# A change to a kernel

A Trainium2 kernel in raw Bass. Each change is traced through the code before it is run; then its result is given, and at the end why.

## The inputs

From the reference program:

~~~python
D_MODEL = 1024
BATCH = 1
SEQ = 256
DEPTH = 2
BLOCK = 128
NORM_EPS = 1e-6
SWA_WINDOW = 128
SWA_HEADS = 4
SWA_KV_HEADS = 2
SWA_HEAD_DIM = 64
CONV_WIDTH = 256
CONV_K = 3
MLA_HEADS = 4
MLA_Q_RANK = 256
MLA_KV_RANK = 128
MLA_NOPE_DIM = 64
MLA_ROPE_DIM = 32
MLA_V_DIM = 64
ROPE_THETA = 10000.0
SB_HEADS = 4
SB_HEAD_DIM = 64
GROUP_WIDTH = 256
N_GROUPS = 4
D_MIX = GROUP_WIDTH * N_GROUPS
A_Q = SWA_HEADS * SWA_HEAD_DIM
A_KV = SWA_KV_HEADS * SWA_HEAD_DIM
SB_W = SB_HEADS * SB_HEAD_DIM
IN_SIZES = (A_Q, A_KV, A_KV,
            CONV_WIDTH, CONV_WIDTH, CONV_WIDTH,
            MLA_Q_RANK, MLA_KV_RANK, MLA_ROPE_DIM,
            SB_W, SB_W, SB_W,
            D_MIX)
D_IN = int(sum(IN_SIZES))
SPLIT_IDX = [int(v) for v in np.cumsum(IN_SIZES)[:-1]]
N_META = 16
DN_HEADS = 4
DN_DK = 128
DN_DV = 128
DN_KEY = DN_HEADS * DN_DK
DN_VAL = DN_HEADS * DN_DV
CONV_W = 4
CHUNK = 64
SA_HEADS = 8
SA_DH = 64
SA_W = SA_HEADS * SA_DH
IDX_HEADS = 8
IDX_DH = 64
K_MAX = 256
def setup_inputs(seed=0):
    out = dict(first_inputs(seed))
    for name, value in second_inputs(seed + 1).items():
        if name != "x":
            out[name + "_2"] = value
    return out
def setup_inputs(seed=0):
    import zlib
    import numpy as np
    out = dict(_drawn_inputs(seed))
    spreads = {}
    factors = {'attn_sinks': 2.828,
     'conv_b': 4.582,
     'mla_q_norm': 2.947,
     'dn_norm_g_2': 8.0,
     'b_grp_2': 8.0,
     'b_rtr_2': 7.144}
    for name, (base, spread) in spreads.items():
        noise = np.random.default_rng([zlib.crc32(name.encode()), seed]).standard_normal(out[name].shape)
        drawn = base * np.exp(spread * noise) if base else spread * noise
        out[name] = __import__('jax').numpy.asarray(drawn.astype(out[name].dtype))
    for name, factor in factors.items():
        out[name] = (out[name] * factor).astype(out[name].dtype)
    return out
~~~

## The kernel

This version passes the check below. Parts that the changes do not touch are left out, as marked.

~~~python
from contextlib import ExitStack
import numpy as np
import concourse.bass as bass
from concourse import mybir
F32 = mybir.dt.float32
I32 = mybir.dt.int32
ALU = mybir.AluOpType
ACT = mybir.ActivationFunctionType
AX = mybir.AxisListType.X
P = 128
D = 1024
KC = D // P
SEQ = 256
META = 16
T = SEQ + META
LAYERS = 2
COL = [0, META, META + P]
ROWS = [META, P, P]
# ... lines 19 to 22 left out
MQ, MKV, MKR, SV, DV, SQ, SK, DQ, DK, CB, CC, CX, GATE = 0, 2, 3, 4, 5, 7, 9, 11, 13, 15, 17, 19, 21
# ... lines 24 to 37 left out
EXPERTS = 32
GROUPS = 4
D_EXP = 256
PAIRS = EXPERTS // 2
PER_GROUP = EXPERTS // GROUPS
PAIRS_A_GROUP = PER_GROUP // 2
# ... lines 44 to 49 stand in the diff
TOPK = 64
ROPE_CHUNKS = [IK, *range(IQ, IQ + 4)] + [chunk + 3 * c for c in range(HEAD_PAIRS) for chunk in (AQ, AK)]
ALPHA = float((2.0 * LAYERS) ** 0.25)
GROUP_ORDER = [2, 0, 1, 3]
def mixer_order_1():
    after = {3: [("latent_sums",)], 5: [("latent_q",)], 6: [("latent_k",)], 7: [("latent_v",)], 8: [("latent_rot",)],
             9: [("tokens",)], 10: [("scores", 0)], 11: [("scores", 1)], 12: [("turn", 0)], 13: [("weigh", 0), ("scores", 2)],
             14: [("turn", 1)], 15: [("weigh", 1), ("scores", 3)], 16: [("turn", 2), ("square", 0)], 17: [("weigh", 2), ("norm", 0)],
             18: [("turn", 3)], 19: [("weigh", 3), ("square", 1)], 20: [("norm", 1), ("stick_z",)],
             21: [("stick_soft",), ("conv", 0)], 22: [("conv", 1)], 23: [("stick_sums",)], 24: [("square", 2)],
             25: [("stick_probs",), ("norm", 2)], 26: [("stick_out",), ("square", 3)], 27: [("norm", 3)]}
# ... lines 61 to 74 left out
def mixer_order():
# ... lines 76 to 83 left out
        elif j in (15, 16):
# ... lines 85 to 102 left out
    for i in range(6):
        tiles = [t for t in (1, 2, 0) if i < levels(t)]
# ... lines 105 to 139 left out
    for step in order:
        if step[0] in kinds:
# ... lines 142 to 152 left out
    at = 0
# ... lines 154 to 161 left out
NP1 = _columns(P1, [("w_uq", 2 * 384), ("w_ukv", 512), ("g_post", D)])
NP2 = _columns(P2, [("br", 36), ("wr", KC * 36), ("ln1_g", D), ("ln1_b", D), ("ln2_g", D), ("ln2_b", D)])
NLEV = 7
NC_ = _columns(CONSTS, [("ident", P), ("ones", P), ("freq", 1), ("tri", P), ("upper", P), ("strict", P),
# ... lines 166 to 172 stand in the diff
        lo, hi = CONSTS[name]
        c[rows, lo:hi] = np.asarray(a, np.float32).reshape(-1, hi - lo)
    p, f = np.arange(P)[:, None], np.arange(P)[None, :]
    put("ident", p == f)
# ... lines 177 to 200 left out
    half = np.float32(10000.0) ** (-np.arange(16, dtype=np.float32) / np.float32(16))
    put("freq", np.tile(half, 8)[:, None])
    inv = np.float32(1.0) / (np.float32(10000.0) ** (np.arange(0, 64, 2, dtype=np.float32) / np.float32(64)))
    ang = (np.arange(T, dtype=np.float32)[:, None] * inv[None, :]).astype(np.float32)
    put("cos", np.tile(np.cos(ang).T, (4, 1)))
    put("sin", np.tile(np.sin(ang).T, (4, 1)))
# ... lines 207 to 214 left out
    put("caus", np.where(key <= META + p, 0.0, NEG))
    put("caus2", np.where(key <= META + P + p, 0.0, NEG))
    put("desc", np.broadcast_to(np.arange(32, 0, -1), (P, 32)))
    sel2 = np.zeros((P, 2 * P))
# ... lines 219 to 224 stand in the diff
    def __init__(self, eng, own):
        self.eng, self.own, self.n = eng, own, {}
    def __call__(self, ins, sem=None):
        sem = self.own if sem is None else sem
        ins.then_inc(sem, 1)
        self.n[sem.num] = self.n.get(sem.num, 0) + 1
        self.eng.wait_ge(sem, self.n[sem.num])
# ... lines 232 to 240 left out
        self.slot, self.landed, self.after = {}, {}, {}
        self.count, self.last = {}, {}
# ... lines 243 to 259 left out
        self.count[slot] = self.count.get(slot, 0) + 1
        self.landed[item] = 16 * self.count[slot]
        self.after[item] = self.last.get(slot)
        self.last[slot] = freed
def program(nc, A, out):
    with ExitStack() as ctx:
# ... lines 266 to 268 left out
        def sem(name):
            return ctx.enter_context(nc.semaphore(name))
# ... lines 271 to 275 left out
        res = sb("res", 3, D)
        hT = sb("hT", KC, T)
# ... lines 278 to 281 left out
        cosT = sb("cosT", SEQ)[:, :]
        sinT = sb("sinT", SEQ)[:, :]
        small = sb("small", 160)
        AR = 15136
# ... lines 286 to 291 stand in the diff
            n = int(np.prod(shape))
            v = arena[:, at:at + n]
            if len(shape) == 2:
                v = v.rearrange("p (a b) -> p a b", b=shape[1])
            if len(shape) == 3:
                v = v.rearrange("p (a b c) -> p a b c", b=shape[1], c=shape[2])
            assert at + n <= AR, at + n
            return v, at + n
        def const(name):
            lo, hi = CONSTS[name]
            return cst[:, lo:hi]
        ident, ones, tri = const("ident"), const("ones"), const("tri")
        slot_in = [sem(f"slot_in{i}") for i in range(SLOTS + MORE_SLOTS)]
        ring_used = sem("ring_used")
        up_used = sem("up_used")
        down_used = sem("down_used")
        room_free = sem("room_free")
        start_in = sem("start_in")
        start_head = sem("start_head")
        consts_in = sem("consts_in")
        meta_in = sem("meta_in")
        mixer_over = sem("mixer_over")
        mixer_go = sem("mixer_go")
# ... lines 315 to 320 stand in the diff
        xn_ready = sem("xn_ready")
        tables_vec = sem("tables_vec")
        act_tail, vec_tail = sem("act_tail"), sem("vec_tail")
        tail_projected = sem("tail_projected")
        post_rms_ready = sem("post_rms_ready")
        post_squared = sem("post_squared")
        post_added = sem("post_added")
        pre_rms_ready = sem("pre_rms_ready")
        pre_scaled = sem("pre_scaled")
# ... lines 330 to 357 left out
        names_3 = [
                 "router_order", "choice_order", "meta_copied", "router_in_turned", "router_in_copied", "choices_ready", "choice_exps_ready",
                 "routing_ready", "crowded_ready", "logits_done", "groups_chosen", "slots_counted",
                 "experts_chosen", "places_counted", "group_selected", "group_rows_done", "group_rows_copied",
                 "group_turned", "group_turned_copied", "group_places_in", "pairs_selected", "pairs_weighed",
# ... lines 363 to 373 stand in the diff
            if slot < SLOTS:
# ... lines 375 to 377 left out
        def item_in(pe, item):
            slot = items.slot[item]
            pe.wait_ge(slot_in[slot], items.landed[item])
# ... lines 381 to 464 left out
        sg, at1 = more(at1, KC, SEQ)
# ... lines 466 to 500 left out
        LG = 400
        room = 3 * LG
# ... lines 503 to 516 left out
        lg = arena[:, 0:3 * LG].rearrange("p (t n) -> p t n", n=LG)
# ... lines 518 to 535 left out
        ssq = small[:, 68:72]
# ... lines 537 to 555 stand in the diff
            return eng.value_load(flag[0:1, 0:1], min_val=0, max_val=1)
        def bc(ap, n, axis):
            shape = list(ap.shape)
            shape.insert(axis, n)
            return ap.unsqueeze(axis).broadcast_to(shape)
        JOBS1 = [("mla", 1), ("mla", 2), ("swa", 1), ("swa", 2)]
        def job_keys(job):
            t = job[1]
            first = COL[1]
            tiles = range(1, t + 1)
# ... lines 566 to 598 left out
        def tiles_of(l):
            return range(0 if l < LAYERS - 1 else 1, 3)
# ... lines 601 to 618 left out
        def pe_turn(pe, jobs, j):
            job = jobs[j]
            rows = ROWS[job[1]]
            first, _, tiles = job_keys(job)
# ... lines 623 to 716 left out
        def _(pe):
# ... lines 718 to 882 left out
            for l in range(LAYERS):
# ... lines 884 to 939 left out
                for step in steps(l):
# ... lines 941 to 1095 left out
                    elif kind == "lower":
# ... lines 1097 to 1099 left out
                        for h in range(4):
                            tr = pe.transpose(ps[0:n, by, h * n:(h + 1) * n], uT[t][0:n, h, 0:n], ident[0:n, 0:n])
# ... lines 1102 to 1165 left out
                def gather_group(g):
                    pe.wait_ge(s("group_selected"), g + 1)
                    if g:
                        pe.wait_ge(s("pair_tokens_copied"), 2 * PAIRS_A_GROUP * g)
                    for half in range(2):
                        for t in tiles:
                            n = ROWS[t]
                            mm = pe.matmul(ps[:, 2 + half, :], xsel[0:n, t, :], res[0:n, t, 512 * half:512 * half + 512],
# ... lines 1174 to 1189 stand in the diff
                pe.wait_ge(s("experts_chosen"), 1)
                for t in tiles:
                    for u in range(t0, t + 1):
# ... lines 1193 to 1228 left out
                def experts_all():
                    drain()
                    pe.wait_ge(s("all_lined"), 1)
                    for t in tiles:
                        tr = pe.transpose(ps[0:EXPERTS, 7, COL[t]:COL[t] + ROWS[t]], lg[0:ROWS[t], t, 320:352],
# ... lines 1234 to 1239 left out
                    for t in norm_order(l):
                        for d in range(KC):
# ... lines 1242 to 1245 left out
                            tr = pe.matmul(o, yacc[:, d, COL[t]:COL[t] + ROWS[t]], ident, start=True, stop=True)
# ... lines 1247 to 1259 left out
                def turn(i):
                    pe.wait_ge(s("pair_hidden_ready"), i + 1)
                    for f in range(2):
                        tr = pe.transpose(ps[:, 1, P * f:P * (f + 1)], xh[:, P * f:P * (f + 1)], ident)
                    tr.then_inc(s("pair_hidden_turned"), 1)
                def down(i):
                    w = [item_in(pe, ("down", l, i, 0, e)) for e in range(2)]
# ... lines 1267 to 1278 stand in the diff
                                mm = pe.matmul(ps[64 * e:64 * e + 64, 4 + half, :], xhT[:, f, 64 * e:64 * e + 64],
                                               w[e][:, D * f + 512 * half:D * f + 512 * half + 512],
                                               start=(f == 0), stop=(f == 1))
                        mm.then_inc(s("pair_down_done"), 1)
                def gather_pair(i):
                    q = i % PAIRS_A_GROUP
                    if q == 0:
                        pe.wait_ge(s("pairs_selected"), i // PAIRS_A_GROUP + 1)
                        pe.wait_ge(s("group_rows_copied"), 2 * (i // PAIRS_A_GROUP) + 2)
                    if i:
                        pe.wait_ge(s("pair_tokens_copied"), 2 * i)
                    for k in range(KC):
                        mm = pe.matmul(ps[:, 2 + k // 4, (k % 4) * P:(k % 4 + 1) * P], xrows[:, k * P:(k + 1) * P],
# ... lines 1292 to 1362 stand in the diff
                    experts_grouped()
# ... lines 1364 to 1370 left out
        def _(a):
# ... lines 1372 to 1392 left out
            def head_scale(t, half):
                g_pre = few_all.rearrange("p a b -> p (a b)")[:, NF + FEW1["g_pre"][0]:NF + FEW1["g_pre"][1]]
                a.wait_ge(head_turned, turned_at[1, t, half])
                for k in range(4):
                    c = 4 * half + k
                    LT(a.activation(hT[:, c, COL[t]:COL[t] + P], ps[:, head_banks(1, t)[half], P * k:P * k + P], ACT.Copy,
                                    scale=g_pre[:, c:c + 1]), head_act if k == 3 else None)
            for l in range(LAYERS):
# ... lines 1401 to 1405 left out
                for step in mixer_order_1():
# ... lines 1407 to 1436 left out
                        act_turned(a, L, JOBS1, step[1])
# ... lines 1438 to 1443 stand in the diff
                        for u, lo in ((u1, l1), (u2, l2)):
                            L(a.activation(lo, u, ACT.Abs))
                            L(a.activation(lo, lo, ACT.Exp, scale=-1.0))
# ... lines 1447 to 1495 left out
            for l in range(LAYERS):
# ... lines 1497 to 1651 left out
                for norm in range(2):
# ... lines 1653 to 1691 left out
                    t0 = tiles_of(l)[0]
# ... lines 1693 to 1700 left out
                    def expert_all(i, e):
# ... lines 1702 to 1704 left out
                        for h in range(2):
                            a.dma_start(upw[:, h, :], A["experts"][bass.ds(m + 2 * h * P, P), :])\
                                .then_inc(s("all_up_in"), 16)
                        a.dma_start(downw, A["experts"][bass.ds(m + 4 * P, P), :]).then_inc(s("all_down_in"), 16)
                        a.dma_start(cbb, comb_dram[bass.ds(i * 2 + e, 1), :].broadcast_to([P, T]))\
                            .then_inc(s("all_stored"), 16)
                        for f in range(2):
                            a.wait_ge(s("all_up_done"), n * 2 + (f + 1))
                            a.activation(e1b[:, f, :], ps[:, f, 0:T], ACT.Exp, scale=-1.0).then_inc(s("all_exps_ready"), 1)
# ... lines 1714 to 1720 stand in the diff
                            for e in range(2):
                                expert_all(i, e)
                    LP = Linked(a, s("pair_act_order"))
                    def tokens_in(i):
                        for half in range(2):
                            a.wait_ge(s("pair_gathered"), 2 * i + half + 1)
# ... lines 1727 to 1735 stand in the diff
                        if i:
                            a.wait_ge(s("pair_hidden_ready"), i)
                        LP(a.activation(xe, ps[:, 0, 0:256], ACT.Exp, scale=-1.0))
                        LP(a.activation(xe, xe, ACT.Ln, bias=ones[:, 0:1]))
                        a.activation(xe, xe, ACT.Exp, scale=-1.0).then_inc(s("pair_sigmoid_ready"), 1)
                    def hidden_in(i):
                        a.wait_ge(s("pair_hidden_turned"), i + 1)
                        a.activation(xhT, ps[:, 1, 0:2 * P].rearrange("p (f n) -> p f n", f=2), ACT.Copy)\
                            .then_inc(s("pair_hidden_copied"), 1)
                    def experts_grouped():
                        tokens_in(0)
                        for i in range(PAIRS):
# ... lines 1748 to 1751 left out
                            if i + 1 < PAIRS:
# ... lines 1753 to 1761 stand in the diff
                    with a.Else():
                        experts_all()
        @block.vector
        def _(v):
            MAGIC = 12582912.0
            C1, C2 = 6.28125, 0.0019353071795864769
            V0 = Linked(v, tables_vec)
            V0(v.memset(eps6, 1e-6))
# ... lines 1770 to 1775 stand in the diff
            V0(v.tensor_scalar(cosT, cosT, const("freq"), None, ALU.mult))
            V0(v.tensor_scalar(sinT, cosT, float(1.0 / (2.0 * np.pi)), MAGIC, ALU.mult, ALU.add))
            V0(v.tensor_scalar(sinT, sinT, -MAGIC, None, ALU.add))
# ... lines 1779 to 1789 left out
            VT = Linked(v, vec_tail)
# ... lines 1791 to 1911 left out
            for l in range(LAYERS):
# ... lines 1913 to 2115 left out
                        else:
                            V(v.tensor_copy(st, sview), s("state_ready"))
# ... lines 2118 to 2129 stand in the diff
                        v.wait_ge(*ready(0))
                        b = 4 if which == 1 else 2
                        add = ps[:, b:b + 2, :].rearrange("p a b -> p (a b)") if t else xm[0:META]
# ... lines 2133 to 2139 stand in the diff
                                              in1=prm2(f"ln{which}_g")[0:n], op0=ALU.add, op1=ALU.mult))
                def norm_scaled(t, which):
                    n = ROWS[t]
                    v.wait_ge(deviation_ready, mean_at[l, which, t])
# ... lines 2144 to 2154 left out
                tiles = tiles_of(l)
                t0 = tiles[0]
                nt = len(tiles)
                def c(i, w):
                    return lg[:, t0:, i:i + w]
# ... lines 2160 to 2175 left out
                        ins = v.tensor_scalar(xsel[0:n, t, :], const("slots")[0:n], lg[0:n, t, 384 + g:385 + g], None,
                                              ALU.is_equal)
# ... lines 2178 to 2186 left out
                for k in range(2):
                    src = 64 if k == 0 else 164
# ... lines 2189 to 2194 left out
                    if k == 0:
                        V(v.scalar_tensor_tensor(out=c(164, 32), in0=c(132, 32), scalar=NEG, in1=c(64, 32),
# ... lines 2197 to 2202 stand in the diff
                V(v.tensor_tensor(c(100, 1), c(100, 1), c(45, 1), ALU.mult))
                V(v.reciprocal(c(100, 1), c(100, 1)))
# ... lines 2205 to 2220 stand in the diff
                                         in1=mx[:, 1:2], op0=ALU.mult, op1=ALU.max))
                V(v.tensor_scalar(mx[:, 0:1], mx[:, 0:1], CROWD + 0.5, None, ALU.is_gt))
                V(v.tensor_copy(flag[:, :], mx[:, 0:1]), s("crowded_ready"))
                def expert_all(i, e):
                    n = i * 2 + e
                    for f in range(2):
                        x = e1b[:, f, :]
                        v.wait_ge(s("all_exps_ready"), n * 2 + (f + 1))
                        v.tensor_scalar(x, x, 1.0, None, ALU.add).then_inc(s("all_order"), 1)
# ... lines 2230 to 2232 left out
                        v.tensor_tensor(x, x, ps[:, f, 0:T], ALU.mult).then_inc(s("all_order"), 1)
                        v.wait_ge(s("all_order"), n * 8 + (4 * f + 3))
                        v.tensor_tensor(x, x, ps[:, 2 + f, 0:T], ALU.mult).then_inc(s("all_order"), 1)
                        v.wait_ge(s("all_order"), n * 8 + (4 * f + 4))
                        v.wait_ge(s("all_stored"), n * 16 + 32)
                        v.tensor_tensor(hid[:, f, :], x, cbb, ALU.mult).then_inc(s("all_hidden_ready"), 1)
                    for d in range(KC):
                        v.wait_ge(s("all_down_done"), n * KC + (d + 1))
                        v.tensor_tensor(yacc[:, d, :], yacc[:, d, :], ps[:, 4 + d % 4, 0:T], ALU.add)\
                            .then_inc(s("all_summed"), 1)
                    v.wait_ge(s("all_summed"), n * KC + 2 * KC)
                def experts_all():
                    v.tensor_tensor(c(320, 32), c(132, 32), c(196, 32), ALU.add).then_inc(s("all_lined"), 1)
                    v.wait_ge(s("all_turned"), 1)
                    v.memset(yacc, 0.0).then_inc(s("all_cleared"), 1)
                    v.wait_ge(s("all_cleared"), 1)
                    v.tensor_copy(combT[0:EXPERTS], ps[0:EXPERTS, 7, 0:T]).then_inc(s("all_copied"), 1)
                    v.sem_inc(s("all_summed"), KC)
# ... lines 2251 to 2270 stand in the diff
                    v.tensor_tensor(xh, xh, ps[:, 0, 256:512], ALU.mult).then_inc(s("pair_hidden_ready"), 1)
                def rows_out(i):
                    for half in range(2):
# ... lines 2274 to 2303 stand in the diff
                    experts_grouped()
# ... lines 2305 to 2319 left out
        def _(g):
            def clear(over, n, names_of, go):
                g.wait_ge(over, 3 * n)
# ... lines 2323 to 2328 stand in the diff
                G = Linked(g, s("pool_order"))
                levl = const("lev_l").rearrange("p (i m) -> p i m", m=P)
                for step in order:
# ... lines 2332 to 2341 left out
                    G(g.tensor_tensor(lS[t][0:n, :, 0:n], lT[t][0:n, :, 0:n], bc(levl[0:n, i, 0:n], 4, 1), ALU.mult),
# ... lines 2343 to 2348 stand in the diff
    a1 = np.cumsum([0, 256, 128, 128, 256, 256, 256, 256, 128, 32, 256, 256, 256, 1024])
    r = [np.arange(a1[i], a1[i + 1]) for i in range(13)]
# ... lines 2351 to 2359 left out
    def items(w, cols):
        n = len(cols) // 256
        w = w[:, :, cols].reshape(LAYERS, KC, P, n, 2, P)
        return np.ascontiguousarray(w.transpose(0, 3, 2, 4, 1, 5)).reshape(LAYERS * n * P, 2 * D)
# ... lines 2364 to 2409 left out
~~~

## The check

Each version is built for the chip and then run in the instruction-level simulator with its race detector on. The run must end, and the outputs must be finite and agree with the reference within bounds. A version can fail by a data race, a semaphore race, a deadlock, NaN or inf, wrong values, a read of memory that it has not written, or a refusal by the build. The simulator fills memory that was never written with NaN and refuses most reads of bytes that still belong to an earlier tile.

## Change 1, to the kernel above

~~~diff
--- before.py
+++ after.py
@@ -44,6 +44,8 @@
 GROUP_SLOTS = P
 EXPERT_SLOTS = GROUP_SLOTS // 2
 CROWD = GROUP_SLOTS
+NO_ROW = 4096
+SENT = EXPERTS // 2 - PER_GROUP // 2
 ITEMS_MIX2 = ITEMS_P2 + ITEMS_WO
 PAIR_ITEMS = 6
 ITEMS_MOE = PAIR_ITEMS * PAIRS
@@ -166,7 +168,7 @@
                         ("swa_mask", 2 * P), ("mla_mask", 2 * P), ("lev_u", NLEV * P), ("lev_l", NLEV * P),
                         ("rot", P), ("rot96", 32), ("cos", T), ("sin", T),
                         ("sel", 4 * P), ("selb", 4 * P), ("caus", T), ("caus2", T), ("desc", 32), ("sel2", 2 * P),
-                        ("slots", GROUP_SLOTS)])
+                        ("slots", GROUP_SLOTS), ("row_codes", 6)])
 def constants():
     c = np.zeros((P, NC_), np.float32)
     def put(name, a, rows=slice(None)):
@@ -219,6 +221,8 @@
     sel2[0, :P] = 1.0
     sel2[1, P:] = 1.0
     put("sel2", sel2)
+    codes = [NO_ROW - (COL[t] + T * r + np.arange(P)) for t in range(3) for r in range(2)]
+    put("row_codes", np.stack(codes, 1))
     put("slots", np.broadcast_to(np.arange(1, GROUP_SLOTS + 1), (P, GROUP_SLOTS)))
     return c
 class Linked:
@@ -286,6 +290,7 @@
         arena = sb("arena", AR)
         posi = ctx.enter_context(nc.sbuf_tensor("posi", [P, SEQ], I32))
         ps = ctx.enter_context(nc.psum_tensor("ps", [P, 8, 512], F32))
+        chosen = [nc.dram_tensor(f"chosen_{l}", (2 * T, D), F32, kind="Internal").ap() for l in range(LAYERS)]
         comb_dram = nc.dram_tensor("comb_dram", (EXPERTS, T), F32, kind="Internal").ap()
         items = Ring()
         def more(at, *shape):
@@ -315,6 +320,7 @@
         experts_over = sem("experts_over")
         experts_go = sem("experts_go")
         out_done = sem("out_done")
+        zeros_out = sem("zeros_out")
         seen = sem("seen")
         layer_seen = sem("layer_seen")
         tables_done = sem("tables_done")
@@ -363,11 +369,16 @@
                  "pairs_turned", "pairs_turned_copied", "pair_gathered", "pair_tokens_copied", "pair_sigmoid_ready",
                  "pair_hidden_ready", "pair_hidden_turned", "pair_hidden_copied", "pair_down_done",
                  "pair_rows_copied", "pair_summed", "pair_act_order", "pair_vec_order",
-                 "group_sums_copied", "experts_back",
-                 "all_lined", "all_turned", "all_cleared", "all_copied", "all_stored", "all_order", "all_up_in", "all_down_in",
-                 "all_up_done", "all_exps_ready", "all_hidden_ready", "all_down_done", "all_summed"]
+                 "group_sums_copied", "experts_back", "slot_codes_done", "slot_codes_read", "rows_sent_0", "rows_sent_1",
+                 "chosen_in",
+                 "all_lined", "all_copied", "all_summed"]
+        in_place_of = {"all_turned": "pair_gathered", "all_cleared": "pair_sigmoid_ready", "all_stored": "pair_tokens_copied",
+                       "all_order": "pair_hidden_ready", "all_up_in": "pair_hidden_turned", "all_down_in": "pair_hidden_copied",
+                       "all_up_done": "pair_down_done", "all_exps_ready": "pair_summed", "all_hidden_ready": "pairs_turned",
+                       "all_down_done": "pairs_turned_copied"}
         S = {n: lsem(n) for n in names + names_2 + names_3}
         S |= {n: S[other] for n, other in zip(names_1, names_2)}
+        S |= {n: S[other] for n, other in in_place_of.items()}
         def s(n):
             return S[n]
         def place_of(slot):
@@ -537,19 +548,25 @@
         wi = small[:, 72:96]
         elast = small[:, 96:108]
         ecol = small[:, 108:120]
-        xy, ax = more(room, GROUPS, D)
-        xselT, ax = more(ax, GROUPS, T)
+        xy, ax = more(room, D)
+        xselT, ax = more(ax, T)
         xsel, ax = more(ax, 3, P)
         xrows, ax = more(ax, D)
-        xplaces, ax = more(ax, 2 * PER_GROUP)
+        xplaces, ax = more(ax, 3 * PER_GROUP)
         psel, ax = more(ax, PER_GROUP, EXPERT_SLOTS)
         pselw, ax = more(ax, PER_GROUP, EXPERT_SLOTS)
-        pselT, ax = more(ax, 2, PAIRS_A_GROUP, P)
+        pselT, ax = more(ax, PAIRS_A_GROUP, P)
         xg, ax = more(ax, KC, P)
         xe, ax = more(ax, 256)
         xh, ax = more(ax, 256)
         xhT, ax = more(ax, 2, P)
-        xo, ax = more(ax, D)
+        xo, ax = more(ax, 2, D)
+        slot_weights, ax = more(ax, 2, PAIRS_A_GROUP)
+        slot_rows = posi[:, 0:2 * PAIRS_A_GROUP].rearrange("p (a b) -> p a b", a=2)
+        late_rows, al = more(AR - 4 * D, 2, 2, D)
+        assert ax <= AR - 4 * D
+        chosen_rows = [late_rows[:, 0], hT.rearrange("p k n -> p (k n)")[:, 0:2 * D].rearrange("p (r d) -> p r d", r=2),
+                       late_rows[:, 1]]
         flag = ctx.enter_context(nc.sbuf_tensor("flag", [P, 1], I32))
         def branch(eng):
             eng.wait_ge(s("crowded_ready"), 1)
@@ -1174,16 +1191,20 @@
                                            start=(t == t0), stop=(t == 2))
                         mm.then_inc(s("group_rows_done"), 1)
                 def turn_group(g):
-                    for t in tiles:
-                        n = ROWS[t]
-                        tr = pe.transpose(ps[:, 4, COL[t]:COL[t] + n], xsel[0:n, t, :], ident[0:n, 0:n])
-                    tr.then_inc(s("group_turned"), 1)
+                    if g:
+                        pe.wait_ge(s("pair_rows_copied"), 2 * (PAIRS_A_GROUP * g - 2))
+                    if g == GROUPS - 1:
+                        for t in tiles:
+                            n = ROWS[t]
+                            tr = pe.transpose(ps[:, 4, COL[t]:COL[t] + n], xsel[0:n, t, :], ident[0:n, 0:n])
+                        tr.then_inc(s("group_turned"), 1)
                     if g == 0:
                         pe.wait_ge(s("routing_ready"), 1)
                     for t in tiles:
                         n = ROWS[t]
-                        mm = pe.matmul(ps[:, 5, 0:2 * PER_GROUP], xsel[0:n, t, :],
-                                       lg[0:n, t, 256 + 2 * PER_GROUP * g:256 + 2 * PER_GROUP * (g + 1)],
+                        mm = pe.matmul(ps[:, 5, 0:3 * PER_GROUP], xsel[0:n, t, :],
+                                       lg[0:n, t, 256:352].rearrange("p (w e) -> p w e", w=3)
+                                       [:, :, PER_GROUP * g:PER_GROUP * (g + 1)],
                                        start=(t == t0), stop=(t == 2))
                     mm.then_inc(s("group_places_in"), 1)
                 gather_group(0)
@@ -1267,12 +1288,11 @@
                     pe.wait_ge(s("pair_hidden_copied"), i + 1)
                     if i:
                         pe.wait_ge(s("pair_rows_copied"), 2 * i)
-                    else:
+                    if i % PAIRS_A_GROUP == 2 and i + 2 < PAIRS:
+                        pe.wait_ge(s("pairs_selected"), i // PAIRS_A_GROUP + 2)
+                    if i == SENT - 2:
                         pe.wait_ge(s("group_turned_copied"), 1)
                         pe.wait_ge(s("pairs_turned_copied"), 1)
-                    if i % PAIRS_A_GROUP == 2:
-                        pe.wait_ge(s("group_turned_copied"), i // PAIRS_A_GROUP + 2 if i + 2 < PAIRS else GROUPS)
-                        pe.wait_ge(s("pairs_turned_copied"), i // PAIRS_A_GROUP + 2 if i + 2 < PAIRS else GROUPS)
                     for half in range(2):
                         for f in range(2):
                             for e in range(2):
@@ -1292,71 +1312,71 @@
                                        psel[:, 2 * q:2 * q + 2, :], start=True, stop=True)
                         if k % 4 == 3:
                             mm.then_inc(s("pair_gathered"), 1)
-                def turn_pairs(g):
-                    pe.wait_ge(s("pairs_weighed"), g + 1)
+                def slot_codes(g):
+                    pe.wait_ge(s("pairs_selected"), g + 1)
                     if g:
-                        pe.wait_ge(s("pair_rows_copied"), 2 * (PAIRS_A_GROUP * g - 2))
+                        pe.wait_ge(s("slot_codes_read"), g)
+                    both = xplaces[:, PER_GROUP:3 * PER_GROUP].rearrange("p (w e) -> p w e", w=2)
+                    for q in range(PAIRS_A_GROUP):
+                        mm = pe.matmul(ps[:, 6, 4 * q:4 * q + 4], psel[:, 2 * q:2 * q + 2, :],
+                                       both[:, :, 2 * q:2 * q + 2], start=True, stop=True)
+                    mm.then_inc(s("slot_codes_done"), 1)
+                def turn_pairs():
+                    pe.wait_ge(s("pairs_weighed"), 1)
+                    pe.wait_ge(s("pair_rows_copied"), 2 * (SENT - 2))
                     for q in range(PAIRS_A_GROUP):
                         tr = pe.transpose(ps[:, 5, P * q:P * (q + 1)], pselw[:, 2 * q:2 * q + 2, :], ident)
                     tr.then_inc(s("pairs_turned"), 1)
                 def add_up(i):
-                    g, q = i // PAIRS_A_GROUP, i % PAIRS_A_GROUP
+                    q = i - SENT
                     if q == 0:
-                        pe.wait_ge(s("pairs_turned_copied"), g + 1)
-                        if g:
-                            pe.wait_ge(s("group_sums_copied"), g)
+                        pe.wait_ge(s("slot_codes_read"), GROUPS - 1)
                     for half in range(2):
                         pe.wait_ge(s("pair_rows_copied"), 2 * i + half + 1)
-                        mm = pe.matmul(ps[:, 6 + half, :], pselT[:, g % 2, q, :], xo[:, 512 * half:512 * half + 512],
+                        mm = pe.matmul(ps[:, 6 + half, :], pselT[:, q, :], xo[:, i % 2, 512 * half:512 * half + 512],
                                        start=(q == 0), stop=(q == PAIRS_A_GROUP - 1))
-                    mm.then_inc(s("pair_summed"), 1)
+                        if i == PAIRS - 1:
+                            mm.then_inc(s("pair_summed"), 1)
                 def experts_grouped():
                     gather_pair(0)
-                    turn_pairs(0)
                     for i in range(PAIRS):
                         g, q = i // PAIRS_A_GROUP, i % PAIRS_A_GROUP
                         up_half(i, 0)
                         if i:
                             turn(i - 1)
-                        if q == 3 and g + 1 < GROUPS:
-                            turn_pairs(g + 1)
+                        else:
+                            slot_codes(0)
+                        if q == 3 and g + 2 < GROUPS:
+                            slot_codes(g + 1)
+                        elif q == 3 and g + 2 == GROUPS:
+                            turn_pairs()
                         up_half(i, 1)
                         if i:
                             down(i - 1)
                         if i + 1 < PAIRS:
                             gather_pair(i + 1)
-                        if i:
+                        if i > SENT:
                             add_up(i - 1)
                         if q == 2 and g + 1 < GROUPS:
                             gather_group(g + 1)
                             turn_group(g + 1)
-                    def back(t, groups):
+                    def back(t):
                         for half in range(2):
-                            for g in groups:
-                                mm = pe.matmul(ps[0:ROWS[t], 2 * t + half, :], xselT[:, g, COL[t]:COL[t] + ROWS[t]],
-                                               xy[:, g, 512 * half:512 * half + 512],
-                                               start=(g == 0), stop=(g == GROUPS - 1))
+                            pe.wait_ge(s("group_sums_copied"), half + 1)
+                            mm = pe.matmul(ps[0:ROWS[t], 2 * t + half, :], xselT[:, COL[t]:COL[t] + ROWS[t]],
+                                           xy[:, 512 * half:512 * half + 512], start=True, stop=True)
                             if half or t == 2:
                                 mm.then_inc(s("experts_back"), 1)
-                    pe.wait_ge(s("group_sums_copied"), GROUPS - 1)
-                    pe.wait_ge(s("group_turned_copied"), GROUPS)
-                    pe.wait_ge(s("pair_tokens_copied"), 2 * PAIRS)
-                    for half in range(2):
-                        for g in range(GROUPS - 1):
-                            pe.matmul(ps[:, 2 + half, :], xselT[:, g, COL[1]:COL[1] + P],
-                                      xy[:, g, 512 * half:512 * half + 512], start=(g == 0), stop=False)
                     turn(PAIRS - 1)
                     down(PAIRS - 1)
                     add_up(PAIRS - 1)
-                    pe.wait_ge(s("group_sums_copied"), GROUPS)
-                    back(1, [GROUPS - 1])
+                    back(1)
                     if t0 == 0:
-                        for g in range(GROUPS):
-                            for q in range(4):
-                                mm = pe.matmul(ps[32 * q:32 * q + META, 0, 0:256], xselT[:, g, 0:META],
-                                               xy[:, g, 256 * q:256 * q + 256], start=(g == 0), stop=(g == GROUPS - 1))
+                        for q in range(4):
+                            mm = pe.matmul(ps[32 * q:32 * q + META, 0, 0:256], xselT[:, 0:META],
+                                           xy[:, 256 * q:256 * q + 256], start=True, stop=True)
                         mm.then_inc(s("experts_back"), 1)
-                    back(2, range(GROUPS))
+                    back(2)
                 turn_group(0)
                 crowded = branch(pe)
                 with pe.If(crowded < 1):
@@ -1438,6 +1458,8 @@
                     elif kind == "weigh":
                         act_out(a, L, JOBS1, step[1])
                     elif kind == "sigmoid":
+                        if l == 0 and step[1] == 0:
+                            a.wait_ge(zeros_out, 16 * LAYERS)
                         sigmoid(a, L, sg[:, step[1], :], projT[:, GATE + step[1], META:T], s("gate_sigmoid_ready"))
                     elif kind == "stick_z":
                         a.wait_ge(s("stick_z_scaled"), 2)
@@ -1714,7 +1736,6 @@
                     def experts_all():
                         a.wait_ge(s("all_copied"), 1)
                         a.wait_ge(s("group_rows_copied"), 2)
-                        a.wait_ge(s("group_turned_copied"), 1)
                         a.dma_start(comb_dram, combT[0:EXPERTS]).then_inc(s("all_stored"), 16)
                         a.wait_ge(s("all_stored"), 16)
                         with a.Fori(0, PAIRS) as i:
@@ -1727,9 +1748,9 @@
                             a.activation(xg[:, 4 * half:4 * half + 4, :],
                                          ps[:, 2 + half, :].rearrange("p (k n) -> p k n", k=4), ACT.Copy)\
                                 .then_inc(s("pair_tokens_copied"), 1)
-                    def turned_in(g):
-                        a.wait_ge(s("group_turned"), g + 1)
-                        a.activation(xselT[:, g, COL[t0]:T], ps[:, 4, COL[t0]:T], ACT.Copy)\
+                    def turned_in():
+                        a.wait_ge(s("group_turned"), 1)
+                        a.activation(xselT[:, COL[t0]:T], ps[:, 4, COL[t0]:T], ACT.Copy)\
                             .then_inc(s("group_turned_copied"), 1)
                     def gate_sigmoid(i):
                         a.wait_ge(up_used, 2 * PAIRS * l + 2 * i + 2)
@@ -1753,9 +1774,12 @@
                                 tokens_in(i + 1)
                             if q == 2 and g + 1 < GROUPS:
                                 rows_in(g + 1)
-                                turned_in(g + 1)
+                                if g + 2 == GROUPS:
+                                    turned_in()
                         hidden_in(PAIRS - 1)
-                    turned_in(0)
+                        a.wait_ge(s("pair_summed"), 2)
+                        a.wait_ge(s("group_sums_copied"), 1)
+                        a.activation(xy[:, 512:D], ps[:, 7, :], ACT.Copy).then_inc(s("group_sums_copied"), 1)
                     crowded = branch(a)
                     with a.If(crowded < 1):
                         experts_grouped()
@@ -1770,6 +1794,7 @@
             V0(v.memset(eps5, 1e-5))
             V0(v.memset(small[:, 0:32], 0.0))
             V0(v.memset(gsm, 0.0))
+            V0(v.memset(sg[:, 0, :], 0.0))
             v.wait_ge(start_in, 32)
             v.wait_ge(start_head, 32)
             V0(v.tensor_copy(cosT, posi[:, :]))
@@ -2118,12 +2143,13 @@
                 def norm_sums(t, which, ready):
                     n = ROWS[t]
                     r = res[0:n, t, :]
+                    scale = ALPHA if which == 1 else 1.0
                     if t == 2:
                         for half in range(2):
                             b = (2 if which == 1 else 4) + half
                             v.wait_ge(*ready(half))
                             hs = slice(512 * half, 512 * half + 512)
-                            VT(v.scalar_tensor_tensor(out=r[:, hs], in0=r[:, hs], scalar=ALPHA, in1=ps[:, b, :], op0=ALU.mult,
+                            VT(v.scalar_tensor_tensor(out=r[:, hs], in0=r[:, hs], scalar=scale, in1=ps[:, b, :], op0=ALU.mult,
                                                       op1=ALU.add, accum_out=ssum[:, 2 + half:3 + half]))
                         VT(v.tensor_scalar(lnm[:, 2:3], ssum[:, 2:3], ssum[:, 3:4], -1.0 / D, ALU.add, ALU.mult), mean_ready)
                     else:
@@ -2133,7 +2159,7 @@
                         if which == 1 and t == 0:
                             for q in range(4):
                                 VT(v.tensor_copy(xm[0:META, 256 * q:256 * q + 256], ps[32 * q:32 * q + META, 0, 0:256]))
-                        VT(v.scalar_tensor_tensor(out=r, in0=r, scalar=ALPHA, in1=add, op0=ALU.mult, op1=ALU.add,
+                        VT(v.scalar_tensor_tensor(out=r, in0=r, scalar=scale, in1=add, op0=ALU.mult, op1=ALU.add,
                                                   accum_out=ssum[0:n, t:t + 1]))
                         VT(v.tensor_scalar(lnm[0:n, t:t + 1], ssum[0:n, t:t + 1], -1.0 / D, None, ALU.mult), mean_ready)
                     VT(v.scalar_tensor_tensor(out=cen[0:n, t, :], in0=r, scalar=lnm[0:n, t:t + 1],
@@ -2197,6 +2223,10 @@
                                                  op0=ALU.mult, op1=ALU.add))
                 V(v.tensor_tensor(c(352, 32), c(132, 32), c(196, 32), ALU.add), s("experts_chosen"))
                 V(v.tensor_tensor(c(99, 1), c(98, 1), c(96, 1), ALU.subtract), s("choices_ready"))
+                codes = const("row_codes").rearrange("p (t r) -> p t r", r=2)[:, t0:, :]
+                V(v.tensor_tensor(c(320, 32), c(352, 32), bc(codes[:, :, 0], 32, 2), ALU.mult))
+                V(v.scalar_tensor_tensor(out=c(320, 32), in0=c(196, 32), scalar=float(-T), in1=c(320, 32),
+                                         op0=ALU.mult, op1=ALU.add))
                 v.wait_ge(s("choice_exps_ready"), 1)
                 V(v.tensor_reduce(lg[:, t0:, 45], c(40, 4), AX, ALU.add))
                 V(v.tensor_scalar(c(100, 1), c(99, 1), 1.0, None, ALU.add))
@@ -2205,16 +2235,11 @@
                 V(v.tensor_tensor(c(101, 1), c(100, 1), c(99, 1), ALU.mult))
                 V(v.tensor_tensor(c(132, 32), c(132, 32), each(100, 32), ALU.mult))
                 V(v.tensor_tensor(c(196, 32), c(196, 32), each(101, 32), ALU.mult))
-                packed = c(256, 64).rearrange("p t (g w e) -> p t g w e", g=GROUPS, w=2)
-                for t in tiles:
-                    V(v.tensor_tensor(packed[:, t - t0, :, 1, :], lg[:, t, 132:164].rearrange("p (g e) -> p g e", g=GROUPS),
-                                      lg[:, t, 196:228].rearrange("p (g e) -> p g e", g=GROUPS), ALU.add))
+                V(v.tensor_tensor(c(288, 32), c(132, 32), c(196, 32), ALU.add))
                 v.wait_ge(s("places_counted"), 1)
-                for t in tiles:
-                    V(v.scalar_tensor_tensor(out=packed[:, t - t0, :, 0, :],
-                                             in0=ps[:, 7, 32 * t:32 * t + 32].rearrange("p (g e) -> p g e", g=GROUPS),
-                                             scalar=1.0, in1=lg[:, t, 352:384].rearrange("p (g e) -> p g e", g=GROUPS),
-                                             op0=ALU.add, op1=ALU.mult), s("routing_ready") if t == 2 else None)
+                counts = ps[:, 7, 0:96].rearrange("p (t e) -> p t e", t=3)[:, t0:, :]
+                V(v.scalar_tensor_tensor(out=c(256, 32), in0=counts, scalar=1.0, in1=c(352, 32), op0=ALU.add, op1=ALU.mult),
+                  s("routing_ready"))
                 V(v.tensor_reduce(mx[:, 0:1], ps[:, 7, 96:128], AX, ALU.max))
                 V(v.tensor_reduce(mx[:, 1:2], ps[:, 7, 128:132], AX, ALU.max))
                 V(v.scalar_tensor_tensor(out=mx[:, 0:1], in0=mx[:, 0:1], scalar=float(GROUP_SLOTS // EXPERT_SLOTS),
@@ -2251,20 +2276,34 @@
                     with v.Fori(0, PAIRS) as i:
                         for e in range(2):
                             expert_all(i, e)
+                    VP(v.tensor_scalar(slot_rows.rearrange("p a b -> p (a b)"), const("slots")[:, 0:2 * PAIRS_A_GROUP], 0.0,
+                                       float(NO_ROW), ALU.mult, ALU.add))
+                    v.sem_inc(s("pair_rows_copied"), 2 * SENT)
+                    chosen_added()
                 VP = Linked(v, s("pair_vec_order"))
                 def select_pairs(g):
                     v.wait_ge(s("group_places_in"), g + 1)
-                    VP(v.tensor_copy(xplaces, ps[:, 5, 0:2 * PER_GROUP]))
+                    VP(v.tensor_copy(xplaces, ps[:, 5, 0:3 * PER_GROUP]))
                     v.tensor_tensor(psel, bc(const("slots")[:, 0:EXPERT_SLOTS], PER_GROUP, 1),
                                     bc(xplaces[:, 0:PER_GROUP], EXPERT_SLOTS, 2), ALU.is_equal)\
                         .then_inc(s("pairs_selected"), 1)
                     v.wait_ge(s("pairs_selected"), g + 1)
+                    if g < GROUPS - 1:
+                        return
                     v.tensor_tensor(pselw, psel, bc(xplaces[:, PER_GROUP:2 * PER_GROUP], EXPERT_SLOTS, 2), ALU.mult)\
                         .then_inc(s("pairs_weighed"), 1)
-                def pairs_in(g):
-                    v.wait_ge(s("pairs_turned"), g + 1)
-                    v.tensor_copy(pselT[:, g % 2].rearrange("p q n -> p (q n)"), ps[:, 5, :])\
+                def pairs_in():
+                    v.wait_ge(s("pairs_turned"), 1)
+                    v.tensor_copy(pselT.rearrange("p q n -> p (q n)"), ps[:, 5, :])\
                         .then_inc(s("pairs_turned_copied"), 1)
+                def slot_codes_in(g):
+                    v.wait_ge(s("slot_codes_done"), g + 1)
+                    found = ps[:, 6, 0:4 * PAIRS_A_GROUP].rearrange("p (q w e) -> p w e q", w=2, e=2)
+                    for e in range(2):
+                        r = slice(64 * e, 64 * e + 64)
+                        VP(v.tensor_copy(slot_weights[r, g % 2], found[r, 0, e]))
+                        VP(v.tensor_scalar(slot_rows[r, g % 2], found[r, 1, e], -1.0, float(NO_ROW), ALU.mult, ALU.add),
+                           s("slot_codes_read") if e else None)
                 def hidden(i):
                     v.wait_ge(s("pair_sigmoid_ready"), i + 1)
                     VP(v.tensor_tensor(xh, xe, ps[:, 0, 0:256], ALU.mult))
@@ -2274,30 +2313,47 @@
                         v.wait_ge(s("pair_down_done"), 2 * i + half + 1)
                         if half == 1:
                             v.sem_inc(down_used, 1)
-                        v.tensor_copy(xo[:, 512 * half:512 * half + 512], ps[:, 4 + half, :])\
-                            .then_inc(s("pair_rows_copied"), 1)
-                def sums_in(g):
-                    v.wait_ge(s("pair_summed"), PAIRS_A_GROUP * (g + 1))
-                    v.tensor_copy(xy[:, g, :], ps[:, 6:8, :].rearrange("p a b -> p (a b)"))\
-                        .then_inc(s("group_sums_copied"), 1)
+                        elif 2 <= i < SENT + 2:
+                            v.wait_ge(s(f"rows_sent_{i % 2}"), 16 * (i // 2))
+                        x = xo[:, i % 2, 512 * half:512 * half + 512]
+                        if i < SENT:
+                            w = slot_weights[:, i // PAIRS_A_GROUP % 2, i % PAIRS_A_GROUP:i % PAIRS_A_GROUP + 1]
+                            v.tensor_scalar(x, ps[:, 4 + half, :], w, None, ALU.mult).then_inc(s("pair_rows_copied"), 1)
+                        else:
+                            v.tensor_copy(x, ps[:, 4 + half, :]).then_inc(s("pair_rows_copied"), 1)
+                def sums_in():
+                    v.wait_ge(s("pair_summed"), 1)
+                    v.tensor_copy(xy[:, 0:512], ps[:, 6, :]).then_inc(s("group_sums_copied"), 1)
+                def chosen_added():
+                    v.wait_ge(s("chosen_in"), 16 * nt)
+                    for t in tiles:
+                        n = ROWS[t]
+                        VP(v.scalar_tensor_tensor(out=res[0:n, t, :], in0=res[0:n, t, :], scalar=ALPHA,
+                                                  in1=chosen_rows[t][0:n, 0, :], op0=ALU.mult, op1=ALU.add))
+                    for t in tiles:
+                        n = ROWS[t]
+                        VP(v.tensor_tensor(res[0:n, t, :], res[0:n, t, :], chosen_rows[t][0:n, 1, :], ALU.add))
                 def experts_grouped():
-                    pairs_in(0)
+                    slot_codes_in(0)
                     select(1)
                     for i in range(PAIRS):
                         g, q = i // PAIRS_A_GROUP, i % PAIRS_A_GROUP
-                        if q == 3 and g + 1 < GROUPS:
-                            pairs_in(g + 1)
+                        if q == 3 and g + 2 < GROUPS:
+                            slot_codes_in(g + 1)
+                        elif q == 3 and g + 2 == GROUPS:
+                            pairs_in()
                         hidden(i)
                         if i:
                             rows_out(i - 1)
-                        if i and q == 0:
-                            sums_in(g - 1)
+                        if i == SENT + 2:
+                            v.wait_ge(s("group_rows_done"), 2 * GROUPS)
+                            chosen_added()
                         if q == 2 and g + 1 < GROUPS:
                             select_pairs(g + 1)
                             if g + 2 < GROUPS:
                                 select(g + 2)
                     rows_out(PAIRS - 1)
-                    sums_in(GROUPS - 1)
+                    sums_in()
                 select_pairs(0)
                 crowded = branch(v)
                 with v.If(crowded < 1):
@@ -2323,6 +2379,11 @@
                 g.sem_inc(layer_seen, 1)
                 g.sem_clear(range(s(names_of[0]).num, s(names_of[-1]).num + 1))
                 g.sem_inc(go, 1)
+            g.wait_ge(tables_vec, 5)
+            g.wait_ge(s("projection_copied"), 8)
+            for y in chosen:
+                g.dma_start(y.rearrange("(p a) (b n) -> p (a b) n", p=32, n=SEQ),
+                            sg[0:32, 0, :].unsqueeze(1).broadcast_to([32, 2 * T // 32 * D // SEQ, SEQ])).then_inc(zeros_out, 16)
             for l in range(LAYERS):
                 clear(mixer_over, l + 1, names + names_2, mixer_go)
             for l in range(LAYERS):
@@ -2343,6 +2404,19 @@
                       s("level_block_ready"))
                 if l < LAYERS - 1:
                     clear(mixer_over, LAYERS + l + 1, names + names_2, mixer_go)
+                for i in range(SENT):
+                    g.wait_ge(s("pair_rows_copied"), 2 * i + 2)
+                    group, q = i // PAIRS_A_GROUP % 2, i % PAIRS_A_GROUP
+                    g.indirect_dma_start(chosen[l], bass.IndirectOffsetOnAxis(ap=slot_rows[:, group, q:q + 1], axis=0),
+                                         xo[:, i % 2, :], None, bounds_check=2 * T - 1, oob_is_err=False)\
+                        .then_inc(s(f"rows_sent_{i % 2}"), 16)
+                for parity in range(2):
+                    g.wait_ge(s(f"rows_sent_{parity}"), 16 * SENT // 2)
+                for t in tiles_of(l):
+                    n = ROWS[t]
+                    src = chosen[l].rearrange("(r k) d -> k r d", r=2)[COL[t]:COL[t] + n]
+                    g.dma_start(chosen_rows[t][0:n], src).then_inc(s("chosen_in"), 16)
+                if l < LAYERS - 1:
                     clear(experts_over, l + 1, names_3, experts_go)
 def _ins(inputs):
     f = {k: np.ascontiguousarray(v) for k, v in inputs.items()}
~~~

### Trace

1. Hunks, in order.
- `NO_ROW = 4096`, `SENT = 12`; constant `row_codes`, 6 columns.
- DRAM `chosen_l` of (544, 1024); semaphore `zeros_out`.
- New `slot_codes_*`, `rows_sent_0/1`, `chosen_in`; ten `all_*` names aliased onto `pair*` semaphores.
- Arena: `xy`, `xselT`, `pselT` shrink, `xo` doubles; `slot_weights`, `slot_rows` (in `posi`), `chosen_rows` (arena end and `hT`).
- PE: `turn_group` (banks 4, 5), waits of `down`, `slot_codes` (bank 6), `turn_pairs`, `add_up` and `back` for group 3 only.
- ACT: `zeros_out` wait, one `turned_in`, copy of bank 7.
- DVE: memset of `sg[:, 0, :]`, `scale`, codes in `c(320, 32)`, `slot_codes_in`, weighted `rows_out`, `chosen_added`, tail of `experts_all`.
- Pool: zero fill, 12 scatters, reload.

2. Space. From `room` = 1200 the sizes 1024, 272, 384, 1024, 24, 512, 512, 512, 1024, 256, 256, 256, 2048, 8 end at 9312, below 15136 − 4096 = 11040. `hT` holds 2176 ≥ 2048 elements. The lines that place other tenants at 11040..15136 are left out.

3. Zero fill. The memsets of `eps6`, `eps5`, `small`, `gsm`, `sg` count 1 to 5, so `g.wait_ge(tables_vec, 5)` is met by the `sg` memset. Both sides are [32, 68, 256], since 544 / 32 = 17 and 17 · 4 = 68. Can the sigmoid overwrite `sg` while it is read? `a.wait_ge(zeros_out, 16 * LAYERS)` asks for 32, the full total of both DMAs. The increments of `projection_copied` are left out.

4. Row codes. When the codes are formed, `c(352, 32)` is the sum of two unweighted one-hots and `c(196, 32)` marks the second choice. A code is 4096 − (COL + p) − 272·r, so `-1.0 * code + NO_ROW` gives row COL + p + 272·r, at most 543. An empty slot yields code 0, row 4096, dropped by `bounds_check=2 * T - 1, oob_is_err=False`. The Trainium skill (DMA: Bandwidth & Descriptors) requires unique indices within one scatter; each (token, choice) owns one row. The output columns `(q w e)` match `both[:, :, 2q:2q+2]`, and partitions 64e.. take expert e.

5. Bank 6. `slot_codes(0)` runs at i = 0, `(1)` at i = 3, `(2)` at i = 7, each waiting `slot_codes_read` ≥ g. The four `start=True` matmuls use disjoint columns and accumulate nothing. `add_up(12)` waits for 3, the last read. `xplaces` is rewritten at i = 2, 6, 10, after `slot_codes_in` waited on `slot_codes_done` 1, 2, 3.

6. Banks 4 and 5. `turn_group(1)` at i = 2 follows `down(1)` and waits `pair_rows_copied` ≥ 4, the second half of pair 1. `down(2)`, `down(6)`, `down(10)` wait `pairs_selected` 2, 3, 4, raised after the linked copy out of bank 5. `down(0)` lost two waits; bank 4 has no transpose at g = 0, and `gather_pair(0)` already waited `pairs_selected` ≥ 1. `turn_pairs` at i = 11 waits `pairs_weighed` 1 and rows 20; `down(10)` waits both `*_turned_copied`, raised by ACT at i = 10 and by `pairs_in` before `hidden(11)`. No cycle forms.

7. `xo` against the scatters. Pair 0 leaves at `pair_rows_copied` ≥ 2; `rows_out(2)` waits `rows_sent_0` ≥ 16, `rows_out(7)` waits `rows_sent_1` ≥ 48, `rows_out(12)` and `(13)` wait 96. Can two DMAs fill one count? Scatter i + 2 needs `rows_out(i + 2)`, which waited for scatter i, so one is in flight per semaphore. `rows_out(14)` follows `down(14)`, issued after `add_up(12)`; the Trainium skill (PSUM — Partial Sum Buffer) states that matmuls complete in program order. Scatters i and i + 1 can overlap in time, on different rows of `chosen[l]`.

8. `slot_rows[:, 0]` is rewritten at i = 7. Its readers, scatters 0 to 3, are covered by `rows_out(4)` and `rows_out(5)`, each waiting 32, both traced before i = 7. `slot_weights[:, 0]` was last read by `rows_out(3)`, whose increment gates `down(4)` and so `rows_out(4)`.

9. Reload. Pool waits 16 · 12 // 2 = 96 on both parities, then issues nt DMAs; `chosen_added` waits `16 * nt`, the total. In the grouped branch `res` is rewritten only after `group_rows_done` ≥ 8, the last gather. ALPHA is applied there once and `scale` is 1.0 for the second norm. Tokens of group 3 read zeros and receive `xy` through `back`.

10. Tail. `pair_summed` reaches 1 after bank 6 and 2 after bank 7. ACT waits `group_sums_copied` ≥ 1 before adding its own increment, so value 1 is DVE's alone. `back(1)` lost the `pair_tokens_copied` wait; `down(15)` waits `pair_hidden_copied` ≥ 16, which ACT raises after `tokens_in(15)`, and the same skill page calls the ScalarE queue strict FIFO. The meta matmuls follow the wait for 2; `back(2)` follows `add_up(15)`, which waited rows 32.

11. Crowded branch. The aliased semaphores have no printed increment before the branch and start at 0. `c(320, 32)` is rewritten after `group_places_in` ≥ 1. The new `VP(...)` call differs: `Linked` keeps `self.n` at build time, and `experts_grouped()` is traced first under `v.If(crowded < 1)`. That trace adds 3 (`select_pairs`), 9 (`slot_codes_in`), 16 (`hidden`) and 6 (`chosen_added`) to the 1 of `select_pairs(0)`, 35 in layer 0. The first `VP` of `experts_all` then waits for 36 while the semaphore holds 2. DVE stops before `sem_inc(pair_rows_copied)`, and Pool stops behind it. This hang is certain whenever `flag` is 1, unless an error stops the run sooner.

12. Is the branch taken? It needs a group above 128 tokens or an expert above 64. With 272 tokens the means are 68 and 17. `b_grp_2` is scaled by 8.0 and `b_rtr_2` by 7.144, but their base draws are left out, so crowding is possible and does not follow from the printed lines.

13. Weighing. No fault was found in the grouped branch. The only fault found, the hang of step 11, depends on routing nearly twice as uneven as the mean for a group. The riskiest new access on the likelier path is the scatter reading `xo` and `slot_rows`, closed by `v.wait_ge(s(f"rows_sent_{i % 2}"), 16 * (i // 2))`. The forecast is a narrow pass, with a deadlock as the first alternative.

Verdict before the run: it passes the check (chance of passing: 52 in 100).

### Result

The version failed with a semaphore race.

~~~text
SemaphoreRace: Pool (I-12377) drains, which waits for semaphore $244 rows_sent_0 to reach 192, the software DGE's count for the DMAs it queued on it, but the semaphore is at 96 after being decremented or cleared without a dma_reset: on hardware Pool is still waiting (dma_reset the semaphore before clearing it).
~~~

## Trying a fix

The message says that Pool, at a drain, needs `rows_sent_0` to hold 192, the software DGE's count, but finds 96. Each layer queues scatters 0, 2, 4, 6, 8 and 10 on it, 6 · 16 = 96, and two layers make 192. The change put the name in `names_3`, so `clear(experts_over, l + 1, names_3, experts_go)` zeroes it after layer 0 while the DGE's count stays; layer 1 brings it back only to 96. `rows_sent_1` and `chosen_in` have the same slip: the latter receives 48, then 32, from Pool's DMAs. A repair must keep the two counts equal. Three semaphores outside the cleared range, waited on with totals over the layers, do so without a reset; `zeros_out` is already handled this way.

~~~diff
--- before.py
+++ after.py
@@ -370,6 +370,5 @@
                  "pair_hidden_ready", "pair_hidden_turned", "pair_hidden_copied", "pair_down_done",
                  "pair_rows_copied", "pair_summed", "pair_act_order", "pair_vec_order",
-                 "group_sums_copied", "experts_back", "slot_codes_done", "slot_codes_read", "rows_sent_0", "rows_sent_1",
-                 "chosen_in",
+                 "group_sums_copied", "experts_back", "slot_codes_done", "slot_codes_read",
                  "all_lined", "all_copied", "all_summed"]
         in_place_of = {"all_turned": "pair_gathered", "all_cleared": "pair_sigmoid_ready", "all_stored": "pair_tokens_copied",
@@ -380,4 +379,5 @@
         S |= {n: S[other] for n, other in zip(names_1, names_2)}
         S |= {n: S[other] for n, other in in_place_of.items()}
+        S |= {n: sem(n) for n in ("rows_sent_0", "rows_sent_1", "chosen_in")}
         def s(n):
             return S[n]
@@ -2315,5 +2315,5 @@
                             v.sem_inc(down_used, 1)
                         elif 2 <= i < SENT + 2:
-                            v.wait_ge(s(f"rows_sent_{i % 2}"), 16 * (i // 2))
+                            v.wait_ge(s(f"rows_sent_{i % 2}"), 16 * (SENT // 2 * l + i // 2))
                         x = xo[:, i % 2, 512 * half:512 * half + 512]
                         if i < SENT:
@@ -2326,5 +2326,5 @@
                     v.tensor_copy(xy[:, 0:512], ps[:, 6, :]).then_inc(s("group_sums_copied"), 1)
                 def chosen_added():
-                    v.wait_ge(s("chosen_in"), 16 * nt)
+                    v.wait_ge(s("chosen_in"), 16 * (3 * l + nt))
                     for t in tiles:
                         n = ROWS[t]
@@ -2412,5 +2412,5 @@
                         .then_inc(s(f"rows_sent_{i % 2}"), 16)
                 for parity in range(2):
-                    g.wait_ge(s(f"rows_sent_{parity}"), 16 * SENT // 2)
+                    g.wait_ge(s(f"rows_sent_{parity}"), 16 * (SENT // 2) * (l + 1))
                 for t in tiles_of(l):
                     n = ROWS[t]
~~~

Nothing clears the three semaphores now, so they end at 192, 192 and 80, the sums of what Pool queued. Layer 1 waits from 112 to 192 for the rows and for 48 + 32 = 80 for the reload. The number of semaphores is unchanged, and the cleared range still ends at `all_summed`. Remaining risks are a left-out line that expects these names in `names_3`, wrong values that the halt hid, and the crowded branch's hang of step 11. A pass is likely. Chance of passing: 82 in 100.

The patched version passed the check.

The pass confirms that the three uncleared semaphores with totals over both layers end the race; the patched version was not run on a chip. The patch cures the fault, adds no order and gives up no part of the change. That the new semaphores lie outside the cleared range rests on the left-out `lsem`. Still to mend are at least the `VP` calls that the crowded branch makes, in `experts_all` and in `chosen_added`, the hang of step 11, which the run did not reach. No hunk was tested alone.

## Why change 1 failed

The deciding rule comes from the message: a semaphore that Pool's DMAs increment must not be cleared without a `dma_reset` where a later Pool drain waits for the software DGE's count on it, since the software DGE keeps its own count of what it queued. Before the change the same clear of `names_3` stood in the kernel, but the printed DMAs on those semaphores are `a.dma_start`, not Pool's. The message says that Pool would stay waiting on hardware; no chip run shows it.

The trace in hindsight. No step visited the clear between layers. Step 1 recorded "New `slot_codes_*`, `rows_sent_0/1`, `chosen_in`" without noting that they join `names_3`. Steps 7 and 9 counted within one layer ("Pool waits 16 · 12 // 2 = 96 on both parities"). Those per-layer numbers are right, but the totals that Pool queues over both layers were never set against what the semaphores hold at the end. The last lines of the Pool hunk show the `clear` call directly after the DMAs, and `g.sem_clear` is printed too. Step 13 then weighed the hang of step 11 as the only fault, while the one that struck is in Pool's code, outside both branches, and needs no crowding.

The hang of step 11 recounts correctly: 35 at build time, then a wait for 36 at value 2. It was not run. The failing run had issued both layers' scatters, so it did not take the crowded branch, which step 12 had left open. A `Linked` counter made anew for the crowded branch, on a semaphore that stands at 0 there, would remove it.

To carry over. When a change adds Pool-issued DMAs, check whether their completion semaphores fall in a range that `sem_clear` resets without `dma_reset`, and compare the total queued over all layers with the value left at the end.
